# A change to a kernel

A Trainium2 kernel in Tile for eight cores. Each change is traced through the code before it is run; then its result is given, and at the end why.

## The inputs

From the reference program:

~~~python
D_MODEL = 2048
BATCH = 1
SEQ = 256
DEPTH = 2
N_MIXERS = 2
N_SSD_LAYERS = (DEPTH + 1) // 2
N_FOX_LAYERS = DEPTH // 2
EPS = 1e-6
SSD_EXPAND = 2
SSD_D_INNER = SSD_EXPAND * D_MODEL
SSD_HEAD_DIM = 64
SSD_N_HEADS = SSD_D_INNER // SSD_HEAD_DIM
SSD_N_GROUPS = 8
SSD_HEADS_PER_GROUP = SSD_N_HEADS // SSD_N_GROUPS
SSD_D_STATE = 128
SSD_CONV_K = 4
SSD_CHUNK = 128
SSD_CONV_DIM = SSD_D_INNER + 2 * SSD_N_GROUPS * SSD_D_STATE
SSD_IN_DIM = SSD_D_INNER + SSD_CONV_DIM + SSD_N_HEADS
FOX_N_HEADS = 16
FOX_HEAD_DIM = 128
FOX_WIDTH = FOX_N_HEADS * FOX_HEAD_DIM
FOX_IN_DIM = 3 * FOX_WIDTH + FOX_N_HEADS
FOX_Q_BLOCK = 128
FFN_HIDDEN = int(math.ceil(8 * D_MODEL / 3 / 256) * 256)
PLE_DIM = 256
kernel_name = "hybrid_ssd_fox_sandwich_ple"
~~~

The reference program's inputs, by name, type and shape, before any split over the cores:

~~~text
x: bfloat16 [1, 256, 2048]
p: bfloat16 [2, 1, 256, 256]
norm_mix_pre: bfloat16 [2, 2048]
norm_mix_post: bfloat16 [2, 2048]
norm_ffn_pre: bfloat16 [2, 2048]
norm_ffn_post: bfloat16 [2, 2048]
ssd_w_in: bfloat16 [1, 2048, 10304]
ssd_conv_w: bfloat16 [1, 4, 6144]
ssd_conv_b: bfloat16 [1, 6144]
ssd_dt_bias: bfloat16 [1, 64]
ssd_a_log: bfloat16 [1, 64]
ssd_d: bfloat16 [1, 64]
ssd_norm_w: bfloat16 [1, 4096]
ssd_w_out: bfloat16 [1, 4096, 2048]
fox_w_in: bfloat16 [1, 2048, 6160]
fox_b_f: bfloat16 [1, 16]
fox_w_out: bfloat16 [1, 2048, 2048]
ffn_w_gate: bfloat16 [2, 2048, 5632]
ffn_w_up: bfloat16 [2, 2048, 5632]
ffn_w_down: bfloat16 [2, 5632, 2048]
ple_w_proj: bfloat16 [2, 256, 2048]
ple_norm: bfloat16 [2, 2048]
ple_w_gate: bfloat16 [2, 2048, 2048]
~~~

## The kernel

This version passes the check below. Parts that the changes do not touch are left out, as marked.

~~~python
from concourse import mybir
import concourse.bass as bass
import concourse.tile as tile
F32 = mybir.dt.float32
BF = mybir.dt.bfloat16
ACT = mybir.ActivationFunctionType
ALU = mybir.AluOpType
MUL, ADD, SUB, MAX, MIN = ALU.mult, ALU.add, ALU.subtract, ALU.max, ALU.min
AX = mybir.AxisListType.X
GRP = [list(range(8))]
EPS = 1e-6
ALL = ("core_a", "core_b", "hbm")
D = 2048
RING = 10
def input_shard_spec():
    return {
        "ssd_dt_bias": (None, ALL),
        "ssd_a_log": (None, ALL),
        "ssd_d": (None, ALL),
        "ssd_norm_w": (None, ALL),
        "ssd_w_out": (None, ALL, None),
        "fox_b_f": (None, ALL),
# ... lines 23 to 30 left out
def kernel(tc, ins, outs):
    nc = tc.nc
    out = outs[0]
    V, S, T, P, Q = nc.vector, nc.scalar, nc.tensor, nc.gpsimd, nc.sync
    from contextlib import ExitStack
    with ExitStack() as es:
        cp = es.enter_context(tc.sbuf_pool(name="const", bufs=1))
# ... lines 38 to 41 left out
        ep = early.enter_context(tc.sbuf_pool(name="early", bufs=1))
        pp = es.enter_context(tc.psum_pool(name="ps", bufs=1))
        cur = [0]
        def mm(shape, dt=F32, name="mm"):
            return pp.tile(shape, dt, name=name, tag=f"mm{cur[0]}", bufs=2)
        def tp(shape, name="tp"):
            return pp.tile(shape, BF, name=name, tag=f"tp{cur[0]}", bufs=1)
        def sm(shape, name="sm"):
            return pp.tile(shape, F32, name=name, tag=f"sm{cur[0]}", bufs=1)
        def kt(shape, dt_, name, bufs=1):
            return kp.tile(shape, dt_, name=name, tag=f"{name}_{cur[0]}", bufs=bufs)
        land = [ap.tile([128, D], BF, name=f"land{b}") for b in range(2)]
        ag = [ap.tile([128, 8, 256], BF, name=f"ag{b}") for b in range(2)]
        ag2 = [ap.tile([128, 8, 256], BF, name=f"ag2{b}") for b in range(2)]
        h3c = [ap.tile([128, 256], F32, name=f"h3c{b}") for b in range(2)]
        hsh = [ap.tile([128, 256], F32, name=f"hsh{b}") for b in range(2)]
        pst = ap.tile([128, 8, 4], F32, name="pst")
        fss = [ap.tile([128, 8], F32, name=f"fss{b}") for b in range(2)]
# ... lines 60 to 64 left out
        def send(dst, src, **kw):
            s = cc.sems[nsem[0]]
            nsem[0] += 1
            inc = cc.remote_dma_broadcast_einops(dst, src, remote_sem=s, **kw)
            cc.wait_inc(s, inc, acquire=[dst])
        es.enter_context(tc.manual_schedule())
        pidq = Q.partition_id()
        x = ins["x"]
        xt = [kp.tile([128, D], BF, name=f"xt{b}", tag=f"part_{b}", bufs=1) for b in range(2)]
        npre = cp.tile([16, 128], BF, name="npre")
        Q.dma_start(out=npre[:], in_=ins["norm_mix_pre"][0, :].rearrange("(k p) -> k p", p=128))
        for b in range(2):
            Q.dma_start(out=xt[b][:], in_=x[0, b * 128:(b + 1) * 128, :])
        def ring(shape, name):
            return wp.tile(shape, BF, name=name, tag="ring", bufs=RING)
        win = ins["ssd_w_in"][0].rearrange("(k p) c -> p k c", p=128)
        w_dt = cp.tile([128, 16, 8], BF, name="w_dt")
        w_xbc, w_z = [], []
        def load_x(n):
            t = ring([128, 16, 256], f"w_x{n}")
            for g in range(0, 16, 8):
                ks = slice(g, g + 8)
                Q.dma_start(out=t[:, ks, :], in_=win[:, ks, bass.ds(pidq * 512 + 4096 + n * 256, 256)])
            w_xbc.append(t)
        Q.dma_start(out=w_dt[:], in_=win[:, :, bass.ds(pidq * 8 + 10240, 8)])
        load_x(0)
        cw = ep.tile([5, 768], BF, name="cw")
        cwd, cbd = ins["ssd_conv_w"], ins["ssd_conv_b"]
        for o, n, c0, st in ((0, 512, 0, 512), (512, 128, 4096, 128), (640, 128, 5120, 128)):
            Q.dma_start(out=cw[0:1, o:o + n], in_=cbd[0:1, bass.ds(pidq * st + c0, n)])
            Q.dma_start(out=cw[1:5, o:o + n], in_=cwd[0, :, bass.ds(pidq * st + c0, n)])
        def bc(src_row, n, name):
            t = cp.tile([128, n], BF, name=name)
            Q.dma_start(out=t[:], in_=src_row.partition_broadcast(128))
            return t
        dtb = bc(ins["ssd_dt_bias"][0, :], 8, "dtb")
        alog = bc(ins["ssd_a_log"][0, :], 8, "alog")
        dsk = bc(ins["ssd_d"][0, :], 8, "dsk")
        snw = cp.tile([4, 128], BF, name="snw")
        Q.dma_start(out=snw[:], in_=ins["ssd_norm_w"][0, :].rearrange("(k p) -> k p", p=128))
        t = ring([128, 16, 256], "w_bc")
        for n in range(2):
            Q.dma_start(out=t[:, :, n * 128:(n + 1) * 128], in_=win[:, :, bass.ds(pidq * 128 + 8192 + n * 1024, 128)])
        w_bc = t
        load_x(1)
        w_xbc.append(w_bc)
        for n in range(2):
            t = ring([128, 16, 256], f"w_z{n}")
            Q.dma_start(out=t[:], in_=win[:, :, bass.ds(pidq * 512 + n * 256, 256)])
            w_z.append(t)
        def rows2(src, name, spans):
            res = []
            for n in range(0, len(spans), 2):
                t = ring([128, 2, D], f"{name}{n}")
                for q in range(2):
                    r, m = spans[n + q]
                    for c in range(0, D, 1024):
                        Q.dma_start(out=t[0:m, q, c:c + 1024], in_=src[r:r + m, c:c + 1024])
                    res.append(t[0:m, q, :])
            return res
        def kpieces(name, n, cuts, load):
            res = []
            for lo, hi in zip(cuts, cuts[1:]):
                t = ring([128, hi - lo, n], f"{name}{lo}")
                load(t, lo, hi)
                res += [t[:, k, :] for k in range(hi - lo)]
            return res
        def load_gu(i):
            res = [[[None] * 16 for _ in range(2)] for _ in range(2)]
            vs = [ins[nm][i].rearrange("(k p) c -> p k c", p=128) for nm in ("ffn_w_gate", "ffn_w_up")]
            for lo in range(0, 32, 11):
                for m in range(2):
# ... lines 137 to 147 left out
        def load_dn(i):
            spans = [(n * 352 + c * 128, 96 if c == 2 else 128) for n in range(2) for c in range(3)]
            return rows2(ins["ffn_w_down"][i], f"w_dn{i}", spans)
        def load_pg(i):
            t = ring([128, 16, 256], f"w_pg{i}")
            v = ins["ple_w_gate"][i].rearrange("(k p) c -> p k c", p=128)
            for k in range(0, 16, 2):
                Q.dma_start(out=t[:, k:k + 2, :], in_=v[:, k:k + 2, :])
            return t
        w_so = rows2(ins["ssd_w_out"][0], "w_so", [(g * 128, 128) for g in range(4)])
        hf = [ap.tile([128, 256], F32, name=f"hf{b}") for b in range(2)]
        h0 = []
        for b in range(2):
            t = ap.tile([128, 256], BF, name=f"h0{b}")
            Q.dma_start(out=t[:], in_=x[0, bass.ds(pidq * 16 + b * 128, 16), :].rearrange("t (j f) -> (t j) f", f=256))
            h0.append(t)
        w8 = ep.tile([8, 6, 256], BF, name="w8")
# ... lines 165 to 170 left out
        for i in range(2):
            t = ep.tile([128, 2, 256], BF, name=f"w_pp{i}")
            Q.dma_start(out=t[:], in_=ins["ple_w_proj"][i].rearrange("(k p) c -> p k c", p=128))
            w_pp.append(t)
            t = ep.tile([128, 2, 256], BF, name=f"p_tm{i}")
            Q.dma_start(out=t[:], in_=ins["p"][i, 0].rearrange("(b p) c -> p b c", p=128))
            p_tm.append(t)
        plw = [bc(ins["ple_norm"][i, :], 256, f"plw{i}") for i in range(2)]
        mpw = bc(ins["norm_mix_pre"][1, bass.ds(pidq * 256, 256)], 256, "mpw")
        bfb = bc(ins["fox_b_f"][0, :], 2, "bfb")
        fin = ins["fox_w_in"][0].rearrange("(k p) c -> p k c", p=128)
        w_ff = cp.tile([128, 16, 2], BF, name="w_ff")
        w_gu = [load_gu(0)]
        w_dn = [load_dn(0)]
        w_pg = [load_pg(0)]
        Q.dma_start(out=w_ff[:], in_=fin[:, :, bass.ds(pidq * 2 + 6144, 2)])
        def load_fi(t, lo, hi):
            for s in (2, 0, 1):
                Q.dma_start(out=t[:, :, s * 256:(s + 1) * 256],
                            in_=fin[:, lo:hi, bass.ds(pidq * 256 + s * 2048, 256)])
        w_fi = kpieces("w_fi", 768, (0, 4, 8, 12, 16), load_fi)
        w_fo = rows2(ins["fox_w_out"][0], "w_fo", [(0, 128), (128, 128)])
        w_gu.append(load_gu(1))
        w_dn.append(load_dn(1))
        w_pg.append(load_pg(1))
        onesb = cp.tile([128, 128], BF, name="onesb")
        V.memset(onesb[:], 1.0)
        ident = cp.tile([128, 128], BF, name="ident")
        P.affine_select(out=ident[:], in_=onesb[:], pattern=[[-1, 128]], compare_op=ALU.is_equal,
                        fill=0.0, base=0, channel_multiplier=1)
        onesf = cp.tile([128, 128], F32, name="onesf")
        V.memset(onesf[:], 1.0)
        negh = cp.tile([128, 1], F32, name="negh")
        V.memset(negh[:], -0.5)
        halfrow = cp.tile([1, 256], BF, name="halfrow")
        V.memset(halfrow[:], 0.5)
        zb = cp.tile([128, 128], BF, name="zb")
        V.memset(zb[:], 0.0)
        identf = cp.tile([128, 128], F32, name="identf")
        P.affine_select(out=identf[:], in_=onesf[:], pattern=[[-1, 128]], compare_op=ALU.is_equal,
                        fill=0.0, base=0, channel_multiplier=1)
        def rstd(src, n, name, inv=1.0 / D):
            v = kt([128, n], F32, name + "v")
            V.tensor_scalar(v[:], src, inv, EPS, MUL, ADD)
            r = kt([128, n], F32, name)
            P.tensor_tensor(r[:], v[:], negh[:].broadcast_to([128, n]), ALU.pow)
            return r
        pt = tp([128, 16], "npT")
        T.transpose(pt[:], npre[:], ident[0:16, 0:16])
        npreT = cp.tile([128, 16], F32, name="npreT")
        V.tensor_copy(npreT[:], pt[:])
        xpad = ep.tile([128, 6, 260], BF, name="xpad")
        V.memset(xpad[:, :, 0:4], 0.0)
        uT = ep.tile([128, 16, 256], BF, name="uT")
        xss = ap.tile([128, 2], F32, name="xss")
        dgc = ep.tile([128, 6, 4, 128], BF, name="dgc")
        xjk = dgc[:].rearrange("p a b c -> p (a b c)")[:, 0:D]
        S.activation(xjk, xt[0][:], ACT.Square, accum_out=xss[:, 0:1])
        for b in range(2):
            bs = slice(b * 128, (b + 1) * 128)
            for g in range(2):
                cur[0] = g
                ps = tp([128, 8, 128], "xT")
                for c in range(8):
                    k = g * 8 + c
                    T.transpose(ps[:, c, :], xt[b][:, k * 128:(k + 1) * 128], ident[:])
                    if c == 4:
                        V.tensor_tensor(uT[:, g * 8:g * 8 + 5, bs], ps[:, 0:5, :],
                                        npreT[:, g * 8:g * 8 + 5].unsqueeze(2).broadcast_to([128, 5, 128]), MUL)
                    if c > 4:
                        S.activation(uT[:, k, bs], ps[:, c, :], ACT.Copy, scale=npreT[:, k:k + 1])
        S.activation(xjk, xt[1][:], ACT.Square, accum_out=xss[:, 1:2])
        rx = rstd(xss[:], 2, "rx")
        hrx = ap.tile([128, 2], F32, name="hrx")
        V.tensor_scalar(hrx[:], rx[:], 0.5, None, MUL)
        rb = ep.tile([128, 256], F32, name="rb")
        dgs = []
        for b in range(2):
            dg = ep.tile([128, 128], F32, name=f"dg{b}")
            V.tensor_scalar(dg[:], identf[:], rx[:, b:b + 1], None, MUL)
            dgs.append(dg)
        tri = cp.tile([128, 128], BF, name="tri")
        P.affine_select(out=tri[:], in_=onesb[:], pattern=[[1, 128]], compare_op=ALU.is_ge,
                        fill=0.0, base=0, channel_multiplier=-1)
        sl = cp.tile([128, 128], BF, name="sl")
        P.affine_select(out=sl[:], in_=onesb[:], pattern=[[-1, 128]], compare_op=ALU.is_ge,
                        fill=0.0, base=-1, channel_multiplier=1)
        cwT = cp.tile([128, 6, 4], F32, name="cwT")
        def conv_w():
            ps = tp([128, 6, 8], "cwp")
            for c in range(6):
                T.transpose(ps[:, c, 0:5], cw[:, c * 128:(c + 1) * 128], ident[0:5, 0:5])
            V.tensor_scalar(cwT[:], ps[:, :, 1:5], 0.5, None, MUL)
            for c in range(6):
                V.tensor_tensor(dgc[:, c, :, :], ident[:].unsqueeze(1).broadcast_to([128, 4, 128]),
                                cwT[:, c, :].unsqueeze(2).broadcast_to([128, 4, 128]), MUL)
        xc = ep.tile([128, 6, 256], BF, name="xc")
        def in_proj(c):
            ps = mm([128, 256], name="xbc")
            for k in range(16):
                T.matmul(ps[:], w_xbc[c // 2][:, k, (c % 2) * 128:(c % 2) * 128 + 128], uT[:, k, :], start=k == 0, stop=k == 15)
                if k in (3, 7, 11) and c in (2, 3):
                    yield (0.53, 0, True)
            if c == 0:
                for b in range(2):
                    pr_ = sm([128, 128], "rbp")
                    T.matmul(pr_[:], onesf[:], dgs[b][:], start=True, stop=True)
                    V.tensor_copy(rb[:, b * 128:(b + 1) * 128], pr_[:])
            V.tensor_tensor(xpad[:, c, 4:260], ps[:], rb[:], MUL)
            if c == 0:
                conv_w()
            yield (0.53, 0, True)
        def conv(c):
            pc = mm([128, 256], name="conv")
            T.matmul(pc[:], cw[0:1, c * 128:(c + 1) * 128], halfrow[:], start=True, stop=False)
            for k in range(4):
                T.matmul(pc[:], dgc[:, c, k, :], xpad[:, c, k + 1:k + 257], start=False, stop=k == 3)
            th = ep.tile([128, 256], F32, name="th", bufs=2)
            S.activation(th[:], pc[:], ACT.Tanh)
            V.scalar_tensor_tensor(xc[:, c, :], th[:], 1.0, pc[:], ADD, MUL)
        def decay_in():
            dtr = ap.tile([128, 2, 8], F32, name="dtr")
            for b in range(2):
                ps = sm([128, 8], "dtp")
                for k in range(16):
                    T.matmul(ps[:], uT[:, k, b * 128:(b + 1) * 128], w_dt[:, k, :], start=k == 0, stop=k == 15)
                V.scalar_tensor_tensor(dtr[:, b, :], ps[:], rx[:, b:b + 1], dtb[:], MUL, ADD)
            nab = kt([128, 2, 8], F32, "nab")
            V.scalar_tensor_tensor(nab[:], dtr[:], -1.0, dtr[:], MUL, MIN)
            ex = kt([128, 2, 8], F32, "ex")
            S.activation(ex[:], nab[:], ACT.Exp)
            aexp = cp.tile([128, 8], F32, name="aexp")
            S.activation(aexp[:], alog[:], ACT.Exp)
            lx = kt([128, 2, 8], F32, "lx")
            S.activation(lx[:], ex[:], ACT.Ln, bias=1.0)
            dt = ap.tile([128, 2, 8], F32, name="dt")
            V.scalar_tensor_tensor(dt[:], dtr[:], 0.0, lx[:], MAX, ADD)
            adt = ap.tile([128, 2, 8], F32, name="adt")
            adtb = ap.tile([128, 2, 8], BF, name="adtb")
            for b in range(2):
                V.scalar_tensor_tensor(adt[:, b, :], dt[:, b, :], -1.0, aexp[:], MUL, MUL)
                V.tensor_copy(adtb[:, b, :], adt[:, b, :])
            return dt, adt, adtb
        xdone, pdone = [False], [0]
        def startup():
            yield from in_proj(0)
            dts.append(decay_in())
            yield from in_proj(1)
            yield from in_proj(4)
            conv(0)
            conv(1)
            yield (1.5, 0, True)
            yield from in_proj(5)
            conv(4)
            yield (0.8, 0, True)
            cur[0] = 1
            conv(5)
            yield (0.8, 0, True)
            pdone[0] = 1
            yield from in_proj(2)
            yield from in_proj(3)
            conv(2)
            yield (0.8, 0, True)
            conv(3)
            xdone[0] = True
            yield (0.8, 0, True)
            yield from z_proj()
        dts = []
        sz = []
        def z_proj():
            for b in range(2):
                ps = mm([128, 512], name="zp")
                for n in range(2):
                    for k in range(16):
                        T.matmul(ps[:, n * 256:(n + 1) * 256], uT[:, k, b * 128:(b + 1) * 128], w_z[n][:, k, :],
                                 start=k == 0, stop=k == 15)
                        if k % 4 == 3 and not (n == 1 and k == 15):
                            yield (0.53, 0, True)
                th = ep.tile([128, 512], F32, name="thz", bufs=1)
                S.activation(th[:], ps[:], ACT.Tanh, scale=hrx[:, b:b + 1])
                z = ep.tile([128, 512], BF, name=f"sz{b}")
                V.scalar_tensor_tensor(z[:], th[:], 1.0, ps[:], ADD, MUL)
                sz.append(z)
                yield (0.53, 0, True)
        mneg = cp.tile([128, 128], BF, name="mneg")
        gm0 = ep.tile([128, 128], F32, name="gm0")
        gm = cp.tile([128, 128], F32, name="gm")
        p16r = ep.tile([128, 16, 8], BF, name="p16r")
        p16 = cp.tile([128, 16], BF, name="p16")
        sel = cp.tile([128, 8, 16, 8], BF, name="sel")
        e8 = cp.tile([8, 16, 8], BF, name="e8")
        wb = cp.tile([128, 6, 256], BF, name="wb")
        snT = cp.tile([128, 4], F32, name="snT")
        P.affine_select(out=gm0[:], in_=onesf[:], pattern=[[-8, 16], [0, 8]], compare_op=ALU.is_ge,
                        fill=0.0, base=0, channel_multiplier=1)
        P.affine_select(out=gm[:], in_=gm0[:], pattern=[[8, 16], [0, 8]], compare_op=ALU.is_ge,
                        fill=0.0, base=7, channel_multiplier=-1)
        P.affine_select(out=p16r[:], in_=onesb[:].rearrange("p (a b) -> p a b", b=8),
                        pattern=[[-1, 16], [-16, 8]], compare_op=ALU.is_equal,
                        fill=0.0, base=0, channel_multiplier=1)
        P.affine_select(out=e8[:], in_=onesb[0:8, :].rearrange("p (a b) -> p a b", b=8),
                        pattern=[[0, 16], [-1, 8]], compare_op=ALU.is_equal,
                        fill=0.0, base=0, channel_multiplier=1)
        P.affine_select(out=mneg[:], in_=zb[:], pattern=[[-1, 128]], compare_op=ALU.is_ge,
                        fill=-1e30, base=0, channel_multiplier=1)
        def late_consts():
            V.tensor_reduce(out=p16[:], in_=p16r[:], axis=AX, op=MAX)
            V.memset(sel[:], 0.0)
            yield (0, 0, False)
            for j in range(8):
                V.tensor_copy(sel[:, j, :, j], p16[:])
            for n in range(6):
                yield (0.13, 0, False)
                ps = mm([128, 256], name="wbp")
                T.matmul(ps[:], e8[:].rearrange("p a b -> p (a b)"), w8[:, n, :], start=True, stop=True)
                S.copy(wb[:, n, :], ps[:])
        evn = [0]
        def evac(dst, src, scale=None):
            evn[0] ^= 1
            if evn[0]:
                if scale is None:
                    S.copy(dst, src)
                else:
                    S.activation(dst, src, ACT.Copy, scale=scale)
            else:
                if scale is None:
                    V.tensor_copy(dst, src)
                else:
                    V.tensor_scalar(dst, src, scale, None, MUL)
        def out_proj(b, chunks, scale=None, after=None):
            part = kt([128, D], BF, "part")
            for n in range(4):
                ps = mm([128, 512], name="op")
                for i, (l, wr) in enumerate(chunks):
                    T.matmul(ps[:], l, wr[:, n * 512:(n + 1) * 512], start=i == 0, stop=i == len(chunks) - 1)
                evac(part[:, n * 512:(n + 1) * 512], ps[:], scale)
                if n < 3:
                    yield (0.26 * len(chunks), 0, False)
# ... lines 409 to 412 left out
        def post_norm(b, w_idx, h_in, h_out, nm):
            ps = mm([128, 256], name="red")
            for j in range(8):
                T.matmul(ps[:], sel[:, j, :, :].rearrange("p a b -> p (a b)"),
                         land[b][:, j * 256:(j + 1) * 256], start=j == 0, stop=j == 7)
            jk = kt([128, 256], F32, "jk")
            ss = kt([128, 1], F32, "ss")
            S.activation(jk[:], ps[:], ACT.Square, accum_out=ss[:])
            yield (1.1, 0.7, False)
            p1 = sm([128, 1], "ssp")
            T.matmul(p1[:], gm[:], ss[:], start=True, stop=True)
            r = rstd(p1[:], 1, "r1")
            t = kt([128, 256], F32, "pnt")
            V.scalar_tensor_tensor(t[:], ps[:], r[:], wb[:, w_idx, :], MUL, MUL)
            V.tensor_tensor(h_out, t[:], h_in, ADD)
            yield (0.1, 2.0, False)
        def gather_T(b, src_bf, dst):
            ps = tp([128, 2, 128], "gT")
            for f in range(2):
                T.transpose(ps[:, f, :], src_bf[:, f * 128:(f + 1) * 128], ident[:])
            m = kt([128, 128, 2], BF, "gmsg")
            V.tensor_copy(m[:].rearrange("p q f -> p f q"), ps[:])
            send(dst, m[:].rearrange("p q f -> p (q f)"), repeat="R p f -> S p R f")
        def lhs_of(t, k):
            return t[:].rearrange("p r (t k) -> p (r t) k", k=16)[:, :, k]
        def ffn(b, i, h):
            ss = kt([128, 1], F32, "ss2")
            jk = kt([128, 256], F32, "jk")
            S.activation(jk[:], h[:], ACT.Square, accum_out=ss[:])
            yield (0, 0.7, False)
            p1 = sm([128, 1], "ssp2")
            T.matmul(p1[:], gm[:], ss[:], start=True, stop=True)
            r = rstd(p1[:], 1, "rf")
            hn = kt([128, 256], BF, "hn")
            V.scalar_tensor_tensor(hn[:], h[:], r[:], wb[:, i * 3 + 1, :], MUL, MUL)
            yield (0.1, 1.5, False)
            gather_T(b, hn, ag[b][:])
            yield (0.1, 2.8, True)
            while lp[0] is None:
                yield (0, 0.2, True)
            wg, wu = w_gu[i]
            chunks = []
            pend = None
            def finish(n, a):
                pt = tp([128, 3, 128], "aT")
                for c in range(3):
                    m = 96 if c == 2 else 128
                    T.transpose(pt[0:m, c, :], a[:, c * 128:c * 128 + m], ident[:])
                aT = lt([128, 3, 128], BF, "aT", bufs=2)
                S.mul(aT[:, 0:2, :], pt[:, 0:2, :], 0.5)
                V.tensor_scalar(aT[0:96, 2, :], pt[0:96, 2, :], 0.5, None, MUL)
                for c in range(3):
                    m = 96 if c == 2 else 128
                    chunks.append((aT[0:m, c, :], w_dn[i][n * 3 + c]))
            for n in range(2):
                pg = mm([128, 352], name="pg")
                for k in range(16):
                    T.matmul(pg[:], lhs_of(ag[b], k), wg[n][k], start=k == 0, stop=k == 15)
                    if k % 4 == 3 and k < 15:
                        yield (0.72, 0, True)
                th = lt([128, 352], F32, "thg")
                S.activation(th[:], pg[:], ACT.Tanh, scale=0.5)
                s1 = lt([128, 352], F32, "s1")
                V.scalar_tensor_tensor(s1[:], th[:], 1.0, pg[:], ADD, MUL)
                yield (0.72, 0, True)
                pu = mm([128, 352], name="pu")
                for k in range(16):
                    T.matmul(pu[:], lhs_of(ag[b], k), wu[n][k], start=k == 0, stop=k == 15)
                    if k % 4 == 3 and k < 15:
                        if n == 1 and k == 3:
                            finish(0, pend)
                        yield (0.72, 0, True)
                a = lt([128, 352], BF, "a")
                V.tensor_tensor(a[:], s1[:], pu[:], MUL)
                pend = a
                yield (0.72, 0 if n == 0 else 0.5, n == 0)
            finish(1, pend)
            yield (0.2, 0.5, False)
            yield from out_proj(b, chunks)
        lp = [None]
        def lt(shape, dt_, name, bufs=1):
            return lp[0].tile(shape, dt_, name=name, tag=f"{name}_{cur[0]}", bufs=bufs)
        left = [3]
        def early_done():
            left[0] -= 1
            if left[0] == 0:
                early.close()
                lp[0] = es.enter_context(tc.sbuf_pool(name="late", bufs=1, reuse_waits="tile"))
        raws = {}
        pe_ok = [False]
        def ple_prep():
            while not (xdone[0] and len(sz) == 2):
                yield (0, 0.5, True)
            st = ap.tile([128, 4], F32, name="pst_l")
            for i in range(2):
                pT = ep.tile([128, 2, 256], BF, name="pT", tag="pT", bufs=2)
                for k in range(2):
                    pt = tp([128, 256], "pT_")
                    for b in range(2):
                        T.transpose(pt[:, b * 128:(b + 1) * 128], p_tm[i][:, b, k * 128:(k + 1) * 128], ident[:])
                    S.copy(pT[:, k, :], pt[:])
                    yield (0.2, 0.5, True)
                for b in range(2):
                    ps = sm([128, 256], "pep")
                    for k in range(2):
                        T.matmul(ps[:], pT[:, k, b * 128:(b + 1) * 128], w_pp[i][:, k, :], start=k == 0, stop=k == 1)
                    rw = ap.tile([128, 256], F32, name=f"per{i}{b}")
                    V.tensor_copy(rw[:], ps[:])
                    jk = kp.tile([128, 256], F32, name="jkp", tag="jkp", bufs=1)
                    n = i * 2 + b
                    S.activation(jk[:], rw[:], ACT.Square, accum_out=st[:, n:n + 1])
                    raws[n] = rw
                    yield (0.26, 0.5, True)
            early_done()
            send(pst[:], st[:], repeat="R p f -> S p R f")
            yield (0, 4, False)
            tot = ap.tile([128, 4], F32, name="ptot")
            V.tensor_reduce(out=tot[:], in_=pst[:].rearrange("p r f -> p f r"), axis=AX, op=ADD)
            r = rstd(tot[:], 4, "rpe")
            yield (0, 2, False)
            pe_ok[0] = True
            for n in range(4):
                V.scalar_tensor_tensor(raws[n][:], raws[n][:], r[:, n:n + 1], plw[n // 2][:], MUL, MUL)
            yield (0, 1, True)
        def ple(b, i, h):
# ... lines 538 to 550 left out
            V.scalar_tensor_tensor(t[:], th[:], 1.0, raws[i * 2 + b][:], ADD, MUL)
            return t
        st_bf = ep.tile([128, 512], BF, name="st_bf")
        def ekt(shape, dt_, name):
            return ep.tile(shape, dt_, name=name, tag=f"{name}_{cur[0]}", bufs=1)
        def ekt1(shape, dt_, name):
            return ep.tile(shape, dt_, name=name, tag=name, bufs=1)
        Ms, eds = [], []
        def ssd_pre():
            while not pdone[0]:
                yield (0, 0.3, False)
            dt, adt, adtb = dts[0]
            pt = tp([128, 4], "snT")
            T.transpose(pt[:], snw[:], ident[0:4, 0:4])
            V.tensor_copy(snT[:], pt[:])
            yield (0.1, 1.0, False)
            for b in range(2):
                bs = slice(b * 128, (b + 1) * 128)
                lh = ekt1([128, 8, 128], BF, "lh")
                for r in range(2):
                    rs_ = slice(r * 4, r * 4 + 4)
                    V.tensor_tensor(lh[:, rs_, :], sl[:].unsqueeze(1).broadcast_to([128, 4, 128]),
                                    adt[:, b, rs_].unsqueeze(2).broadcast_to([128, 4, 128]), MUL)
                ps = sm([128, 128], "cb")
                T.matmul(ps[:], xc[:, 4, bs], xc[:, 5, bs], start=True, stop=True)
                cbm = ekt1([128, 128], BF, "cbm")
                V.tensor_tensor(cbm[:], ps[:], tri[:], MUL)
                yield (0.1, 1.2, False)
                L = ekt1([128, 8, 128], BF, "L")
                for g in range(2):
                    ps = mm([128, 4, 128], name="seg")
                    for r in range(4):
                        T.matmul(ps[:, r, :], lh[:, g * 4 + r, :], tri[:], start=True, stop=True)
                    S.activation(L[:, g * 4:g * 4 + 4, :], ps[:], ACT.Exp)
                ps = sm([128, 8], "dec")
                T.matmul(ps[:], sl[:] if b == 0 else tri[:], adtb[:, b, :], start=True, stop=True)
                ed = ep.tile([128, 8], F32, name=f"ed{b}")
                S.activation(ed[:], ps[:], ACT.Exp)
                if b == 0:
                    pb = tp([128, 128], "btm")
                    T.transpose(pb[:], xc[:, 4, bs], ident[:])
                    S.copy(bt[:], pb[:])
                yield (0.6, 1.0, False)
                M = ep.tile([128, 8, 128], BF, name=f"M{b}")
                for g in range(2):
                    gs = slice(g * 4, g * 4 + 4)
                    V.tensor_tensor(M[:, gs, :], L[:, gs, :], cbm[:].unsqueeze(1).broadcast_to([128, 4, 128]), MUL)
                yield (0, 0.5, False)
                Ms.append(M)
                eds.append(ed)
        bt = ep.tile([128, 128], BF, name="bt")
        st_ok = [False]
        def ssd(b):
            bs = slice(b * 128, (b + 1) * 128)
            while len(Ms) <= b or not xdone[0] or len(sz) < b + b:
                yield (0, 0.2, False)
            dt, adt, adtb = dts[0]
            M, ed = Ms[b], eds[b]
            px = tp([128, 512], "xtm")
            for c in range(4):
                T.transpose(px[:, c * 128:(c + 1) * 128], xc[:, c, bs], ident[:])
            px3 = px[:].rearrange("p (r d) -> p r d", r=8)
            xd = ekt([128, 8, 64], BF, "xd")
            V.tensor_tensor(xd[:], px3, dsk[:].unsqueeze(2).broadcast_to([128, 8, 64]), MUL)
            xdt = ekt([128, 8, 64], BF, "xdt")
            V.tensor_tensor(xdt[:], px3, dt[:, b, :].unsqueeze(2).broadcast_to([128, 8, 64]), MUL)
            if b == 0:
                xds = ep.tile([128, 8, 64], BF, name="xds", tag="yo")
                V.tensor_tensor(xds[:], xdt[:], ed[:].unsqueeze(2).broadcast_to([128, 8, 64]), MUL)
            yield (0.3, 0.8, False)
            py = mm([128, 512], name="py")
            T.matmul(py[:], ident[:], xd[:].rearrange("p r d -> p (r d)"), start=True, stop=False)
            if b == 1:
                while not st_ok[0]:
                    yield (0, 0.2, False)
                po = mm([128, 512], name="po")
                T.matmul(po[:], xc[:, 5, bs], st_bf[:], start=True, stop=True)
                yo = ekt1([128, 8, 64], BF, "yo")
                V.tensor_tensor(yo[:], po[:].rearrange("p (r d) -> p r d", r=8),
                                ed[:].unsqueeze(2).broadcast_to([128, 8, 64]), MUL)
            yield (0.5, 0.6, False)
            for r in range(8):
                T.matmul(py[:, r * 64:(r + 1) * 64], M[:, r, :], xdt[:, r, :], start=False, stop=False,
                         skip_group_check=True)
            if b == 1:
                T.matmul(py[:], ident[:], yo[:].rearrange("p r d -> p (r d)"), start=False, stop=True)
            else:
                T.matmul(py[:], zb[:], xd[:].rearrange("p r d -> p (r d)"), start=False, stop=True)
                pst_ = mm([128, 512], name="stp")
                T.matmul(pst_[:], bt[:], xds[:].rearrange("p r d -> p (r d)"), start=True, stop=True)
                S.copy(st_bf[:], pst_[:])
                st_ok[0] = True
            yield (0.6, 0, False)
            while len(sz) <= b:
                yield (0, 0.2, False)
            yz = ekt([128, 512], BF, "yz")
            V.scalar_tensor_tensor(yz[:], py[:], hrx[:, b:b + 1], sz[b][:], MUL, MUL)
            yield (0, 0.9, False)
            pt = tp([128, 4, 128], "yT")
            for c in range(4):
                T.transpose(pt[:, c, :], yz[:, c * 128:(c + 1) * 128], ident[:])
            yT = ekt([128, 4, 128], BF, "yT")
            for c in range(2):
                c2 = slice(c * 2, c * 2 + 2)
                V.tensor_tensor(yT[:, c2, :], pt[:, c2, :], snT[:, c2].unsqueeze(2).broadcast_to([128, 2, 128]), MUL)
            ss = kt([128, 1], F32, "ssg")
            jk = ep.tile([128, 512], BF, name="jkg", tag="lh")
            S.activation(jk[:], yz[:], ACT.Square, accum_out=ss[:])
            rg = rstd(ss[:], 1, "rg", 1.0 / 512)
            yield (0.3, 0.5, False)
            yield from out_proj(b, [(yT[:, c, :], w_so[c]) for c in range(4)], rg[:], early_done)
        kT = ap.tile([128, 2, 2, 128], BF, name="kT")
        vt = ap.tile([128, 2, 256], BF, name="vt")
        lfs = ap.tile([128, 2, 2, 128], BF, name="lfs")
        def fox(b):
            tot = kt([128, 1], F32, "ftot")
            V.tensor_reduce(out=tot[:], in_=fss[b][:], axis=AX, op=ADD)
            r = rstd(tot[:], 1, "rfx")
            rq = kt([128, 1], F32, "rq")
            V.tensor_scalar(rq[:], r[:], 128.0 ** -0.5, None, MUL)
            p1 = mm([128, 512], name="qk")
            p2 = mm([128, 258], name="vf")
            for k in range(16):
                lt_ = ag[b][:, k // 2, (k % 2) * 128:(k % 2) * 128 + 128]
# ... lines 675 to 739 left out
            yield (0.4 * nb, 2.3, False)
            pt = tp([128, 2, nb, 128], "prT")
            for h in range(2):
                for kb in range(nb):
                    T.transpose(pt[:, h, kb, :], prb[:, h, kb, :], ident[:])
            prT = lt([128, 2, nb, 128], BF, "prT")
            V.tensor_copy(prT[:], pt[:])
            yield (0.2, 0.6, False)
            po = mm([128, 2, 128], name="oT")
            for h in range(2):
                for kb in range(nb):
# ... lines 751 to 754 left out
            yield (0.2, 0.6, False)
            yield from out_proj(b, [(oT[:, h, :], w_fo[h]) for h in range(2)])
        foxed = [False]
        def net(b):
            yield from ssd(b)
            if b == 0:
                yield from late_consts()
            yield from post_norm(b, 0, h0[b][:], hf[b][:], "r0")
            yield from ffn(b, 0, hf[b])
            yield from post_norm(b, 2, hf[b][:], hf[b][:], "r1")
            t = yield from ple(b, 0, hf[b])
            h = kt([128, 256], F32, "h4")
            V.scalar_tensor_tensor(h[:], t[:], 0.5, h3c[b][:], MUL, ADD)
            m = kt([128, 256], BF, "m4")
            jk = kt([128, 256], F32, "jk")
            ss = kt([128, 1], F32, "ss4")
            hw = kt([128, 256], BF, "hn")
            V.tensor_tensor(hw[:], h[:], mpw[:], MUL)
            S.activation(jk[:], h[:], ACT.Square, accum_out=ss[:])
            yield (2.1, 1.6, False)
            ps = tp([128, 256], "h4T")
            for f in range(2):
                T.transpose(ps[:, f * 128:(f + 1) * 128], hw[:, f * 128:(f + 1) * 128], ident[:])
            S.copy(m[:], ps[:])
            send(ag[b][:], m[:], repeat="R p f -> S p R f")
            send(fss[b][:].unsqueeze(2), ss[:], repeat="R p f -> S p R f")
            send(hsh[b][:], h[:], rearrange="R (S t) f -> S (t R) f", sizes={"t": 16})
            yield (0.1, 2.9, True)
            while b == 1 and not foxed[0]:
                yield (0, 0.2, True)
            yield from fox(b)
            foxed[0] = True
            yield from post_norm(b, 3, hsh[b][:], hf[b][:], "r2")
            yield from ffn(b, 1, hf[b])
            yield from post_norm(b, 5, hf[b][:], hf[b][:], "r3")
            t = yield from ple(b, 1, hf[b])
            m = kt([128, 256], BF, "hn")
            V.scalar_tensor_tensor(m[:], t[:], 0.5, h3c[b][:], MUL, ADD)
            send(ag[b][:], m[:], repeat="R p f -> S p R f")
            Q.dma_start(out=out[0, b * 128:(b + 1) * 128, :].rearrange("p (r f) -> p r f", r=8), in_=ag[b][:])
            yield (2.1, 0, False)
        def setup():
            yield from ple_prep()
        def run(gens):
            live = [[g, b, 0.0, False] for g, b in gens]
            T_ = 0.0
            while live:
                ready = [e for e in live if e[2] <= T_ + 1e-9]
                if not ready:
                    T_ = min(e[2] for e in live)
                    continue
                e = next((e for e in ready if not e[3]), ready[0])
                cur[0] = e[1]
                try:
                    c, lat, bulk = next(e[0])
                except StopIteration:
                    live.remove(e)
                    continue
                T_ += c
                e[2], e[3] = T_ + lat, bulk
        run([(startup(), 1), (ssd_pre(), 0), (net(0), 0), (net(1), 1), (setup(), 1)])
~~~

## The check

Each version is built for the chip and then run in the instruction-level simulator with its race detector on. The run must end, and the outputs must be finite and agree with the reference within bounds. A version can fail by a data race, a semaphore race, a deadlock, NaN or inf, wrong values, a read of memory that it has not written, or a refusal by the build. The simulator fills memory that was never written with NaN and refuses most reads of bytes that still belong to an earlier tile. Tile gives a tile its slot at its first write; tiles of one tag take their slots in the order in which the code first writes them, while other ready work may be reordered; a deadlock over slots is found when the kernel is built.

## Change 1, to the kernel above

~~~diff
--- before.py
+++ after.py
@@ -82,36 +82,29 @@
         w_xbc, w_z = [], []
         def load_x(n):
             t = ring([128, 16, 256], f"w_x{n}")
-            for g in range(0, 16, 8):
-                ks = slice(g, g + 8)
-                Q.dma_start(out=t[:, ks, :], in_=win[:, ks, bass.ds(pidq * 512 + 4096 + n * 256, 256)])
+            Q.dma_start(out=t[:], in_=win[:, :, bass.ds(pidq * 512 + 4096 + n * 256, 256)])
             w_xbc.append(t)
-        Q.dma_start(out=w_dt[:], in_=win[:, :, bass.ds(pidq * 8 + 10240, 8)])
         load_x(0)
-        cw = ep.tile([5, 768], BF, name="cw")
-        cwd, cbd = ins["ssd_conv_w"], ins["ssd_conv_b"]
-        for o, n, c0, st in ((0, 512, 0, 512), (512, 128, 4096, 128), (640, 128, 5120, 128)):
-            Q.dma_start(out=cw[0:1, o:o + n], in_=cbd[0:1, bass.ds(pidq * st + c0, n)])
-            Q.dma_start(out=cw[1:5, o:o + n], in_=cwd[0, :, bass.ds(pidq * st + c0, n)])
-        def bc(src_row, n, name):
-            t = cp.tile([128, n], BF, name=name)
-            Q.dma_start(out=t[:], in_=src_row.partition_broadcast(128))
-            return t
-        dtb = bc(ins["ssd_dt_bias"][0, :], 8, "dtb")
-        alog = bc(ins["ssd_a_log"][0, :], 8, "alog")
-        dsk = bc(ins["ssd_d"][0, :], 8, "dsk")
-        snw = cp.tile([4, 128], BF, name="snw")
-        Q.dma_start(out=snw[:], in_=ins["ssd_norm_w"][0, :].rearrange("(k p) -> k p", p=128))
         t = ring([128, 16, 256], "w_bc")
         for n in range(2):
             Q.dma_start(out=t[:, :, n * 128:(n + 1) * 128], in_=win[:, :, bass.ds(pidq * 128 + 8192 + n * 1024, 128)])
-        w_bc = t
+        Q.dma_start(out=w_dt[:], in_=win[:, :, bass.ds(pidq * 8 + 10240, 8)])
         load_x(1)
-        w_xbc.append(w_bc)
+        w_xbc.append(t)
         for n in range(2):
             t = ring([128, 16, 256], f"w_z{n}")
             Q.dma_start(out=t[:], in_=win[:, :, bass.ds(pidq * 512 + n * 256, 256)])
             w_z.append(t)
+        pids = S.partition_id()
+        cw = ep.tile([5, 768], BF, name="cw")
+        cwd, cbd = ins["ssd_conv_w"], ins["ssd_conv_b"]
+        for o, n, c0, st in ((0, 512, 0, 512), (512, 128, 4096, 128), (640, 128, 5120, 128)):
+            S.dma_start(out=cw[0:1, o:o + n], in_=cbd[0:1, bass.ds(pids * st + c0, n)])
+            S.dma_start(out=cw[1:5, o:o + n], in_=cwd[0, :, bass.ds(pids * st + c0, n)])
+        def bc(src_row, n, name, eng=Q):
+            t = cp.tile([128, n], BF, name=name)
+            eng.dma_start(out=t[:], in_=src_row.partition_broadcast(128))
+            return t
         def rows2(src, name, spans):
             res = []
             for n in range(0, len(spans), 2):
@@ -198,6 +191,11 @@
         ident = cp.tile([128, 128], BF, name="ident")
         P.affine_select(out=ident[:], in_=onesb[:], pattern=[[-1, 128]], compare_op=ALU.is_equal,
                         fill=0.0, base=0, channel_multiplier=1)
+        dtb = bc(ins["ssd_dt_bias"][0, :], 8, "dtb", P)
+        alog = bc(ins["ssd_a_log"][0, :], 8, "alog", P)
+        dsk = bc(ins["ssd_d"][0, :], 8, "dsk", P)
+        snw = cp.tile([4, 128], BF, name="snw")
+        P.dma_start(out=snw[:], in_=ins["ssd_norm_w"][0, :].rearrange("(k p) -> k p", p=128))
         onesf = cp.tile([128, 128], F32, name="onesf")
         V.memset(onesf[:], 1.0)
         negh = cp.tile([128, 1], F32, name="negh")
@@ -215,6 +213,10 @@
             r = kt([128, n], F32, name)
             P.tensor_tensor(r[:], v[:], negh[:].broadcast_to([128, n]), ALU.pow)
             return r
+        for n in range(9):
+            wps = mm([128, 512], name="warm")
+            for c in range(4):
+                T.matmul(wps[:, c * 128:(c + 1) * 128], onesb[:], onesb[:], start=True, stop=True)
         pt = tp([128, 16], "npT")
         T.transpose(pt[:], npre[:], ident[0:16, 0:16])
         npreT = cp.tile([128, 16], F32, name="npreT")
@@ -234,11 +236,11 @@
                 for c in range(8):
                     k = g * 8 + c
                     T.transpose(ps[:, c, :], xt[b][:, k * 128:(k + 1) * 128], ident[:])
-                    if c == 4:
-                        V.tensor_tensor(uT[:, g * 8:g * 8 + 5, bs], ps[:, 0:5, :],
-                                        npreT[:, g * 8:g * 8 + 5].unsqueeze(2).broadcast_to([128, 5, 128]), MUL)
-                    if c > 4:
-                        S.activation(uT[:, k, bs], ps[:, c, :], ACT.Copy, scale=npreT[:, k:k + 1])
+                V.tensor_tensor(uT[:, g * 8:g * 8 + 5, bs], ps[:, 0:5, :],
+                                npreT[:, g * 8:g * 8 + 5].unsqueeze(2).broadcast_to([128, 5, 128]), MUL)
+                for c in range(5, 8):
+                    k = g * 8 + c
+                    S.activation(uT[:, k, bs], ps[:, c, :], ACT.Copy, scale=npreT[:, k:k + 1])
         S.activation(xjk, xt[1][:], ACT.Square, accum_out=xss[:, 1:2])
         rx = rstd(xss[:], 2, "rx")
         hrx = ap.tile([128, 2], F32, name="hrx")
@@ -255,7 +257,7 @@
         sl = cp.tile([128, 128], BF, name="sl")
         P.affine_select(out=sl[:], in_=onesb[:], pattern=[[-1, 128]], compare_op=ALU.is_ge,
                         fill=0.0, base=-1, channel_multiplier=1)
-        cwT = cp.tile([128, 6, 4], F32, name="cwT")
+        cwT = cp.tile([128, 6, 4], BF, name="cwT")
         def conv_w():
             ps = tp([128, 6, 8], "cwp")
             for c in range(6):
@@ -272,13 +274,11 @@
                 if k in (3, 7, 11) and c in (2, 3):
                     yield (0.53, 0, True)
             if c == 0:
+                pr_ = sm([128, 256], "rbp")
                 for b in range(2):
-                    pr_ = sm([128, 128], "rbp")
-                    T.matmul(pr_[:], onesf[:], dgs[b][:], start=True, stop=True)
-                    V.tensor_copy(rb[:, b * 128:(b + 1) * 128], pr_[:])
+                    T.matmul(pr_[:, b * 128:(b + 1) * 128], onesf[:], dgs[b][:], start=True, stop=True)
+                S.copy(rb[:], pr_[:])
             V.tensor_tensor(xpad[:, c, 4:260], ps[:], rb[:], MUL)
-            if c == 0:
-                conv_w()
             yield (0.53, 0, True)
         def conv(c):
             pc = mm([128, 256], name="conv")
@@ -290,11 +290,12 @@
             V.scalar_tensor_tensor(xc[:, c, :], th[:], 1.0, pc[:], ADD, MUL)
         def decay_in():
             dtr = ap.tile([128, 2, 8], F32, name="dtr")
+            pd = sm([128, 2, 8], "dtp")
             for b in range(2):
-                ps = sm([128, 8], "dtp")
                 for k in range(16):
-                    T.matmul(ps[:], uT[:, k, b * 128:(b + 1) * 128], w_dt[:, k, :], start=k == 0, stop=k == 15)
-                V.scalar_tensor_tensor(dtr[:, b, :], ps[:], rx[:, b:b + 1], dtb[:], MUL, ADD)
+                    T.matmul(pd[:, b, :], uT[:, k, b * 128:(b + 1) * 128], w_dt[:, k, :], start=k == 0, stop=k == 15)
+            for b in range(2):
+                V.scalar_tensor_tensor(dtr[:, b, :], pd[:, b, :], rx[:, b:b + 1], dtb[:], MUL, ADD)
             nab = kt([128, 2, 8], F32, "nab")
             V.scalar_tensor_tensor(nab[:], dtr[:], -1.0, dtr[:], MUL, MIN)
             ex = kt([128, 2, 8], F32, "ex")
@@ -311,12 +312,20 @@
                 V.scalar_tensor_tensor(adt[:, b, :], dt[:, b, :], -1.0, aexp[:], MUL, MUL)
                 V.tensor_copy(adtb[:, b, :], adt[:, b, :])
             return dt, adt, adtb
+        dfe = ep.tile([128, 4], BF, name="dfe")
+        dD = ep.tile([128, 4, 128], BF, name="dD")
         xdone, pdone = [False], [0]
         def startup():
             yield from in_proj(0)
+            yield from in_proj(1)
+            conv_w()
+            yield from in_proj(4)
             dts.append(decay_in())
-            yield from in_proj(1)
-            yield from in_proj(4)
+            for hp in range(2):
+                hs = slice(hp * 64, hp * 64 + 64)
+                V.tensor_copy(dfe[hs, :], dsk[hs, :].rearrange("p (c h) -> p c h", h=2)[:, :, hp])
+            V.tensor_tensor(dD[:], ident[:].unsqueeze(1).broadcast_to([128, 4, 128]),
+                            dfe[:].unsqueeze(2).broadcast_to([128, 4, 128]), MUL)
             conv(0)
             conv(1)
             yield (1.5, 0, True)
@@ -334,6 +343,7 @@
             conv(3)
             xdone[0] = True
             yield (0.8, 0, True)
+            sel_consts()
             yield from z_proj()
         dts = []
         sz = []
@@ -373,17 +383,20 @@
                         fill=0.0, base=0, channel_multiplier=1)
         P.affine_select(out=mneg[:], in_=zb[:], pattern=[[-1, 128]], compare_op=ALU.is_ge,
                         fill=-1e30, base=0, channel_multiplier=1)
-        def late_consts():
+        P.memset(sel[:], 0.0)
+        wb_ok = [False]
+        def sel_consts():
             V.tensor_reduce(out=p16[:], in_=p16r[:], axis=AX, op=MAX)
-            V.memset(sel[:], 0.0)
-            yield (0, 0, False)
             for j in range(8):
                 V.tensor_copy(sel[:, j, :, j], p16[:])
+        def late_consts():
+            yield (0, 0, True)
             for n in range(6):
-                yield (0.13, 0, False)
-                ps = mm([128, 256], name="wbp")
+                ps = sm([128, 256], name="wbp")
                 T.matmul(ps[:], e8[:].rearrange("p a b -> p (a b)"), w8[:, n, :], start=True, stop=True)
                 S.copy(wb[:, n, :], ps[:])
+                yield (0.13, 0.5, True)
+            wb_ok[0] = True
         evn = [0]
         def evac(dst, src, scale=None):
             evn[0] ^= 1
@@ -503,6 +516,7 @@
         def ple_prep():
             while not (xdone[0] and len(sz) == 2):
                 yield (0, 0.5, True)
+            yield from late_consts()
             st = ap.tile([128, 4], F32, name="pst_l")
             for i in range(2):
                 pT = ep.tile([128, 2, 256], BF, name="pT", tag="pT", bufs=2)
@@ -570,7 +584,7 @@
                 for r in range(2):
                     rs_ = slice(r * 4, r * 4 + 4)
                     V.tensor_tensor(lh[:, rs_, :], sl[:].unsqueeze(1).broadcast_to([128, 4, 128]),
-                                    adt[:, b, rs_].unsqueeze(2).broadcast_to([128, 4, 128]), MUL)
+                                    adtb[:, b, rs_].unsqueeze(2).broadcast_to([128, 4, 128]), MUL)
                 ps = sm([128, 128], "cb")
                 T.matmul(ps[:], xc[:, 4, bs], xc[:, 5, bs], start=True, stop=True)
                 cbm = ekt1([128, 128], BF, "cbm")
@@ -610,16 +624,13 @@
             for c in range(4):
                 T.transpose(px[:, c * 128:(c + 1) * 128], xc[:, c, bs], ident[:])
             px3 = px[:].rearrange("p (r d) -> p r d", r=8)
-            xd = ekt([128, 8, 64], BF, "xd")
-            V.tensor_tensor(xd[:], px3, dsk[:].unsqueeze(2).broadcast_to([128, 8, 64]), MUL)
             xdt = ekt([128, 8, 64], BF, "xdt")
             V.tensor_tensor(xdt[:], px3, dt[:, b, :].unsqueeze(2).broadcast_to([128, 8, 64]), MUL)
             if b == 0:
                 xds = ep.tile([128, 8, 64], BF, name="xds", tag="yo")
                 V.tensor_tensor(xds[:], xdt[:], ed[:].unsqueeze(2).broadcast_to([128, 8, 64]), MUL)
-            yield (0.3, 0.8, False)
+            yield (0.3, 1.0, False)
             py = mm([128, 512], name="py")
-            T.matmul(py[:], ident[:], xd[:].rearrange("p r d -> p (r d)"), start=True, stop=False)
             if b == 1:
                 while not st_ok[0]:
                     yield (0, 0.2, False)
@@ -628,14 +639,14 @@
                 yo = ekt1([128, 8, 64], BF, "yo")
                 V.tensor_tensor(yo[:], po[:].rearrange("p (r d) -> p r d", r=8),
                                 ed[:].unsqueeze(2).broadcast_to([128, 8, 64]), MUL)
-            yield (0.5, 0.6, False)
+                yield (0.3, 0.7, False)
             for r in range(8):
-                T.matmul(py[:, r * 64:(r + 1) * 64], M[:, r, :], xdt[:, r, :], start=False, stop=False,
-                         skip_group_check=True)
-            if b == 1:
-                T.matmul(py[:], ident[:], yo[:].rearrange("p r d -> p (r d)"), start=False, stop=True)
-            else:
-                T.matmul(py[:], zb[:], xd[:].rearrange("p r d -> p (r d)"), start=False, stop=True)
+                o, hp = py[:, r * 64:(r + 1) * 64], slice(r % 2 * 64, r % 2 * 64 + 64)
+                T.matmul(o, xc[:, r // 2, bs], dD[:, r // 2, hp], start=True, stop=False)
+                if b == 1:
+                    T.matmul(o, ident[:], yo[:, r, :], start=False, stop=False)
+                T.matmul(o, M[:, r, :], xdt[:, r, :], start=False, stop=True)
+            if b == 0:
                 pst_ = mm([128, 512], name="stp")
                 T.matmul(pst_[:], bt[:], xds[:].rearrange("p r d -> p (r d)"), start=True, stop=True)
                 S.copy(st_bf[:], pst_[:])
@@ -650,9 +661,9 @@
             for c in range(4):
                 T.transpose(pt[:, c, :], yz[:, c * 128:(c + 1) * 128], ident[:])
             yT = ekt([128, 4, 128], BF, "yT")
-            for c in range(2):
-                c2 = slice(c * 2, c * 2 + 2)
-                V.tensor_tensor(yT[:, c2, :], pt[:, c2, :], snT[:, c2].unsqueeze(2).broadcast_to([128, 2, 128]), MUL)
+            V.tensor_tensor(yT[:, 0:2, :], pt[:, 0:2, :], snT[:, 0:2].unsqueeze(2).broadcast_to([128, 2, 128]), MUL)
+            for c in range(2, 4):
+                S.activation(yT[:, c, :], pt[:, c, :], ACT.Copy, scale=snT[:, c:c + 1])
             ss = kt([128, 1], F32, "ssg")
             jk = ep.tile([128, 512], BF, name="jkg", tag="lh")
             S.activation(jk[:], yz[:], ACT.Square, accum_out=ss[:])
@@ -757,8 +768,8 @@
         foxed = [False]
         def net(b):
             yield from ssd(b)
-            if b == 0:
-                yield from late_consts()
+            while not wb_ok[0]:
+                yield (0, 0.2, False)
             yield from post_norm(b, 0, h0[b][:], hf[b][:], "r0")
             yield from ffn(b, 0, hf[b])
             yield from post_norm(b, 2, hf[b][:], hf[b][:], "r1")
~~~

### Trace

1. The hunks in order.
 a. Loads: `w_x{n}` becomes one DMA, `w_dt` moves after `w_bc`, `cw` moves to the S queue with `pids`, and `bc` gains `eng`.
 b. `dtb`, `alog`, `dsk`, `snw` move to P DMAs after `ident`.
 c. Nine `warm` tiles, tag `mm0`.
 d. `uT` evacuation moves after all eight transposes (`tp0`, `tp1`).
 e. `cwT` becomes BF; `conv_w` leaves `in_proj`; `rbp` becomes one [128,256] tile (`sm1`), evacuated by S.
 f. `decay_in` uses one `pd` tile and runs after `in_proj(4)`; new `dfe`, `dD`.
 g. `sel` is cleared on P; `sel_consts` runs in `startup`; `late_consts` runs in `ple_prep` on `sm1` and sets `wb_ok`.
 h. `lh` uses `adtb`; `xd` is removed; `py` is built per head with `dD`; half of `yT` goes to S; `net` waits on `wb_ok`.

2. Loads. Does `w_xbc.append(t)` append the wrong tile, given that `load_x(1)` stands between? The `t` in `load_x` is local, so the outer `t` is still `w_bc`. The list is [w_x0, w_x1, w_bc], and `w_xbc[c // 2]` for c = 4, 5 gives index 2, with halves 0 and 128 as loaded. First writes under tag `ring` remain w_x0, w_bc, w_x1, w_z0, w_z1, the old order, so the ten slots rotate as before. `cw` row 0 and rows 1 to 4 are filled over columns 0:512, 512:640 and 640:768, all 768. Its offsets use `pids`, taken on S, the engine that issues these DMAs.

3. `bc` now stands after the z loads; its first call is the P one after `ident`, and `plw`, `mpw`, `bfb` come between with the default `Q`. The definition precedes them all, and `mpw` slices with `pidq` on Q, which agrees. The P DMAs are plain `dma_start` calls without a transpose, and they do not cast, since these same source and destination tensors already went through Q, and the Trainium skill's DMA page restricts casts to GpSimd. Names read later (`dtb` and `alog` in `decay_in`, `dsk` in `startup`, `snw` in `ssd_pre`) are bound before `run`.

4. Warm-up. Each `wps` is 512 fp32 = 2 KiB, one bank, with four separate 128-column groups, each start and stop. Banks: mm0 2, mm1 2, tp0, tp1, sm0, sm1: eight, unchanged. Could nine tiles in two slots block? Only T writes them and nothing reads them, so tile 3 follows tile 1 on the same engine. The next `mm0` user is `seg`, also a T write. `onesb` is memset earlier. Nothing waits on a later instruction.

5. `uT`: for g = 0, V writes k 0..4 and S writes k 5, 6, 7; for g = 1, 8..12 and 13..15. All 16 are covered for both b. The V and S reads of one bank are ordered by Tile's bank-level dependencies.

6. `conv_w`: 0.5 times a bf16 value is a power-of-two scale, so BF `cwT` loses nothing, and the product with `ident` was rounded to BF anyway. `dgc` doubles as `xjk`; both Square instructions are emitted before `run`, so the `dgc` write is a tracked later write. The first reader, `conv(0)`, comes after `conv_w()` in `startup`. Closed.

7. `rbp`: b = 0 fills columns 0:128 with start and stop, then b = 1 does 128:256. Does the second start destroy the first result? The Trainium skill's PSUM page says first_mm clears bits over the bank, not data, and the b = 0 group is already finished. `S.copy(rb[:], pr_[:])` then reads 256 written columns. `pd` is alike: 16 matmuls for b = 0 finish before the start of b = 1, and both reads follow.

8. `decay_in` after `in_proj(4)`: its product `dts[0]` is read in `ssd_pre` after `pdone[0] = 1`, set later in `startup` after `conv(5)`. The writer is first.

9. `dfe`/`dD`. For hp = 1, partitions 64:128 receive `dsk` column 2c+1. Channel c*128+p belongs to head 2c + p//64, so `dfe[p, c]` is the right D. `dD[p,c,j]` is that value on the diagonal. For r = 5: lhsT is `xc[:, 2, bs]`, rhs is `dD[:, 2, 64:128]`, output columns 320:384; row t, column j gives x[256+64+j, t] times D of head 5. Correct. r = 0 and r = 7 follow with `hp` 0:64 and 64:128. Shapes are K = 128, M = 128, N = 64.

10. Is the per-head `start=True` in the bank of `py` harmful? Head 0: start, (yo), M with stop; then head 1 starts and clears the bank's bits. Head 0 has nothing left to add, so its data stand. There is no `yield` inside the r loop, so no other generator breaks in, and every group is opened and closed. For b = 1, `yo[:, r, :]` is added through `ident` once per head, the same sum as the old whole-width matmul. The dropped `zb` matmul only closed the old group.

11. Slots for `py`. In b = 1, `po` is written first and `py` after, both in `mm1`: two slots, and z_proj has ended since `len(sz) < 2` held the start. In b = 0, `py` stays live while it waits for `sz`. Could `ssd_pre` block on `mm0`? Taking T = 0 at `pdone`, the run function places second `seg` at about 7.6 and the first `py` write at 8.0 or later, so both `seg` tiles come before it. `pst_` then takes the other slot and is read at once.

12. Tag `lh`: the `jkg` write of b = 0 follows `sz[0]`, about T = 12, well after `seg` read the second `lh` at 7.6. Tag `yo`: `xds` is read by the `stp` matmul before `st_ok`, and `yo` waits for `st_ok`. No crossing.

13. `lh` from `adtb`: `sl` is 0 or 1 and `lh` is BF, so rounding before or after the mask gives the same bits.

14. `sel`: `P.memset` is emitted before `run`; the eight V copies come in `sel_consts()`, called when `xdone` is set and before z_proj; `post_norm` reads later. `p16r` lies in `early` but is consumed there.

15. `late_consts` reads `w8` from `early`. Could the pool be closed already? `left` starts at 3 and `ple_prep` supplies one `early_done()` after `yield from late_consts()`, so the close cannot precede. Each `wbp` in `sm1` is written and copied before its yield. `wb_ok` is set after n = 5; `net(0)` and `net(1)` poll with 0.2 latency, so `run` advances. `ple_prep` needs only `xdone` and two `sz`, both from `startup`; neither depends on `net`. No cycle.

16. `yT`: c = 0, 1 by V; 2, 3 by S with `snT[:, c:c+1]` F32 as scale, as for `npreT`. `early` loses two `xd` tags (2 KiB) and gains `dD` and `dfe` (1 KiB + 8 bytes), so space shrinks. The left-out parts of `out_proj`, `fox`, `ple` and `load_gu` are not needed by these points.

17. Weighing: no step left a fault. The riskiest new access is the eight groups restarted in one bank of `py`; it is closed by `T.matmul(o, M[:, r, :], xdt[:, r, :], start=False, stop=True)`, which completes each head before the next start. Next is the `w8` read, closed by `early_done()` following `late_consts`. The forecast is that the version passes.

Verdict before the run: it passes the check (chance of passing: 88 in 100).

### Result

The version passed the check.

## Why change 1 passed

A near version failed with a data race:

~~~text
concourse.bass_interp.WorkerRaceCondition: Worker process crashed during simulation: 1 (exit code 1), 2 (exit code 1), 3 (exit code 1), 4 (exit code 1), 5 (exit code 1), 6 (exit code 1), 7 (exit code 1), 8 (exit code 1)
[cut]
~~~

From that version to this one:

~~~diff
--- before.py
+++ after.py
@@ -643,5 +643,5 @@
             for r in range(8):
                 o, hp = py[:, r * 64:(r + 1) * 64], slice(r % 2 * 64, r % 2 * 64 + 64)
-                T.matmul(o, xc[hp, r // 2, bs], dD[hp, r // 2, hp], start=True, stop=False)
+                T.matmul(o, xc[:, r // 2, bs], dD[:, r // 2, hp], start=True, stop=False)
                 if b == 1:
                     T.matmul(o, ident[:], yo[:, r, :], start=False, stop=False)
~~~

The easiest place to break was the D term added into `py`. Each head uses only 64 channels, and the near version contracted over just those: `T.matmul(o, xc[hp, r // 2, bs], dD[hp, r // 2, hp], ...)`. Even heads then start at partition 0 and odd heads at partition 64. These are different row positions in the array, mixed with the full-height matmul from `M`, and all write the one bank of `py`.

The deciding rule comes from the Trainium skill's PSUM page: matmuls of different row tiles may not access one bank at the same time, and software must keep them apart. Tile gives two TensorE instructions queue order only, which does not cover row tiles. The run ended in `WorkerRaceCondition`. The message is cut and names no pair, but the two versions differ only in the rows that this matmul contracts over, so the race lies with these matmuls on `py`.

The passing line, `T.matmul(o, xc[:, r // 2, bs], dD[:, r // 2, hp], start=True, stop=False)`, contracts over all 128 partitions, so every matmul into `py` spans all rows. The sum stays right because `dD` is diagonal: the columns `hp` are zero in the other head's 64 rows. Each head also closes with `stop=True` before the next head's start, so the cleared bits cost no partial sum.

On a chip. No chip run of this version is shown, and a pass in the simulator leaves that open.

The trace in hindsight. The forecast was right. Steps 9 and 10 decided it: the indices of `dD` and the closed group per head. One clause is false, without effect on the verdict: step 3 says that the first call of `bc` is the P one after `ident`, but `plw`, `mpw` and `bfb` call it earlier, on the default `Q`; the definition still precedes them all. The recount agrees: the second `seg` comes at about 7.57 and the first `py` write at about 8.17, against "7.6" and "8.0 or later"; `early` loses 2 KiB and gains 1 KiB plus 8 bytes. The reasons are incomplete, though. Step 9 records "K = 128" but never asks whether all matmuls into `py` use the same rows, which is the point on which the near version failed. The result settles for the simulator the moved loads, the slots of `py` and the reads before `early_done()`. No verdict rested on left-out lines.

To carry over. When small matmuls are packed into one PSUM bank, check the start partition and height of each contraction as well as the start flags: operands cut at partitions 0 and 64 make different row tiles, and queue order on TensorE does not keep those apart when they are of one tiling mode and write the same bank and quadrant.
